# A change to a kernel

A Trainium2 kernel in Tile. Each change is traced through the code before it is run; then its result is given, and at the end why.

## The inputs

From the reference program:

~~~python
D_MODEL = 1024
BATCH = 1
SEQ = 512
DEPTH = 1
D_CONV = D_MODEL // 2
CONV_WIDTH = 31
GROUP_DIM = 64
N_HEADS = 8
N_KV_HEADS = 2
HEAD_DIM = 64
D_ATTN = N_HEADS * HEAD_DIM
D_KV = N_KV_HEADS * HEAD_DIM
WINDOW = 128
BLOCK = 128
D_IN = 2 * D_CONV + D_ATTN + 2 * D_KV
N_GROUPS = 4
EXPERTS_PER_GROUP = 8
N_EXPERTS = N_GROUPS * EXPERTS_PER_GROUP
TOP_K = 2
D_EXPERT = D_MODEL // 4
ALPHA = (2.0 * DEPTH) ** 0.25
BETA = (8.0 * DEPTH) ** -0.25
EPS = 1e-5
NEG_INF = -1e30
kernel_name = "hymba_conformer_swa_sink_hmoe_deepnorm_adaln"
_drawn_inputs = setup_inputs
def setup_inputs(seed: int = 0) -> dict:
    key = jax.random.key(seed)
    ks = jax.random.split(key, 32)
    L, D = DEPTH, D_MODEL
    nrm = lambda k, shp, s: jax.random.normal(k, shp, jnp.float32) * s
    col_scale = jnp.concatenate([
        jnp.full((2 * D_CONV,), BETA), jnp.ones((D_ATTN + D_KV,)), jnp.full((D_KV,), BETA)])
    return {
        "x": nrm(ks[0], (BATCH, SEQ, D), 1.0),
        "c": nrm(ks[1], (BATCH, D), 1.0),
        "w_ada": nrm(ks[2], (L, D, 6 * D), 0.5 * D ** -0.5),
        "b_ada": nrm(ks[3], (L, 6 * D), 0.02),
        "w_in": nrm(ks[4], (L, D, D_IN), D ** -0.5) * col_scale,
        "b_in": nrm(ks[5], (L, D_IN), 0.02),
        "conv_w": nrm(ks[6], (L, CONV_WIDTH, D_CONV), CONV_WIDTH ** -0.5),
        "conv_b": nrm(ks[7], (L, D_CONV), 0.02),
        "conv_ln_g": 1.0 + nrm(ks[8], (L, D_CONV), 0.02),
        "conv_ln_b": nrm(ks[9], (L, D_CONV), 0.02),
        "conv_out_g": 1.0 + nrm(ks[10], (L, D_CONV), 0.02),
        "sinks": nrm(ks[11], (L, N_HEADS), 0.5),
        "attn_out_g": 1.0 + nrm(ks[12], (L, D_ATTN), 0.02),
        "w_out": nrm(ks[13], (L, D_CONV + D_ATTN, D), (D_CONV + D_ATTN) ** -0.5 * BETA),
        "b_out": nrm(ks[14], (L, D), 0.02),
        "ln1_g": 1.0 + nrm(ks[15], (L, D), 0.02),
        "ln1_b": nrm(ks[16], (L, D), 0.02),
        "w_router_group": nrm(ks[17], (L, D, N_GROUPS), D ** -0.5),
        "b_router_group": nrm(ks[18], (L, N_GROUPS), 0.01),
        "w_router_expert": nrm(ks[19], (L, D, N_EXPERTS), D ** -0.5),
        "b_router_expert": nrm(ks[20], (L, N_EXPERTS), 0.01),
        "w_gate": nrm(ks[21], (L, N_EXPERTS, D, D_EXPERT), D ** -0.5 * BETA),
        "w_up": nrm(ks[22], (L, N_EXPERTS, D, D_EXPERT), D ** -0.5 * BETA),
        "w_down": nrm(ks[23], (L, N_EXPERTS, D_EXPERT, D), D_EXPERT ** -0.5 * BETA),
        "ln2_g": 1.0 + nrm(ks[24], (L, D), 0.02),
        "ln2_b": nrm(ks[25], (L, D), 0.02),
    }
def setup_inputs(seed=0):
    import zlib
    import numpy as np
    out = dict(_drawn_inputs(seed))
    spreads = {}
    factors = {'b_ada': 4.806,
     'b_in': 5.545,
     'conv_b': 7.882,
     'conv_ln_g': 8.0,
     'conv_ln_b': 8.0,
     'conv_out_g': 8.0,
     'sinks': 8.0,
     'attn_out_g': 8.0,
     'b_out': 8.0,
     'ln1_g': 2.848,
     'ln1_b': 2.85,
     'w_router_group': 4.556,
     'b_router_group': 8.0,
     'w_router_expert': 4.519,
     'b_router_expert': 8.0,
     'w_gate': 4.15,
     'w_up': 3.991,
     'w_down': 4.012,
     'ln2_g': 2.859,
     'ln2_b': 2.806}
    for name, (base, spread) in spreads.items():
        noise = np.random.default_rng([zlib.crc32(name.encode()), seed]).standard_normal(out[name].shape)
        drawn = base * np.exp(spread * noise) if base else spread * noise
        out[name] = __import__('jax').numpy.asarray(drawn.astype(out[name].dtype))
    for name, factor in factors.items():
        out[name] = (out[name] * factor).astype(out[name].dtype)
    return out
~~~

## The kernel

This version passes the check below. Parts that the changes do not touch are left out, as marked.

~~~python
from contextlib import ExitStack
import concourse.bass as bass
import concourse.tile as tile
from concourse import mybir
from concourse.masks import make_identity
from concourse._compat import with_exitstack
F32 = mybir.dt.float32
F32R = mybir.dt.float32r
BF = mybir.dt.bfloat16
F16 = mybir.dt.float16
I32 = mybir.dt.int32
U32 = mybir.dt.uint32
# ... lines 13 to 16 left out
P = 128
SEQ = 512
D = 1024
NB = 4
KD = 8
# ... lines 22 to 30 left out
def hymba_block(ctx, tc, x, c, w_ada, b_ada, w_in, b_in, conv_w, conv_b, conv_ln_g, conv_ln_b,
                conv_out_g, sinks, attn_out_g, w_out, b_out, ln1_g, ln1_b, w_rg, b_rg, w_re, b_re,
# ... lines 33 to 37 left out
    dbg = dbg or {}
    def pool(name, bufs=1, **kw):
        return ctx.enter_context(tc.tile_pool(name=name, bufs=bufs, **kw))
    cst = pool("cst")
    ringG = pool("ringG")
    grp = [ringG.tile([P, 8192], F32, name=f"grp{i}") for i in range(2)]
    dram = pool("dram", space=bass.MemoryType.DRAM)
    ps1 = ExitStack()
    ps = ps1.enter_context(tc.tile_pool(name="ps", bufs=1, space=bass.MemoryType.PSUM))
    mid = ExitStack()
    pm_ = mid.enter_context(tc.tile_pool(name="mid", bufs=1))
    p1 = ExitStack()
    ph = p1.enter_context(tc.tile_pool(name="ph", bufs=1, side="right"))
    pc1 = p1.enter_context(tc.tile_pool(name="cst1", bufs=1, side="right"))
    inp = ExitStack()
    pi = inp.enter_context(tc.tile_pool(name="inp", bufs=1, side="right"))
    def psA(name):
        return ps.tile([P, 512], F32, tag="A", name=name, bufs=4)
    def psB(name):
        return ps.tile([P, 512], F32, tag="B", name=name, bufs=2)
    def pstp(name):
# ... lines 59 to 66 stand in the diff
    class InOrder:
        def matmul(self, *a, **kw):
            return tc.keep_in_program_order(nc.tensor.matmul(*a, **kw))
        def transpose(self, *a, **kw):
            return tc.keep_in_program_order(nc.tensor.transpose(*a, **kw))
    T = InOrder()
    class Ring:
        def __init__(self, chunks):
            self.ck, self.n, self.todo, self.out, self.end = chunks, len(chunks), [], 0, 0
        def push(self, key, load):
            self.todo.append((key, load))
            self.pump()
        def pump(self):
            while self.todo and self.out < self.end + self.n:
                key, load = self.todo.pop(0)
                i = self.ck[self.out % self.n]
                ck[key] = grp[i // 4][:, i % 4 * 2048:(i % 4 + 1) * 2048]
                load(ck[key])
                self.out += 1
        def done(self, n=1):
            self.end += n
            self.pump()
    ck = {}
    RW, RS = Ring((0, 1, 2)), Ring((4, 5, 6, 3, 7))
    stc = k2("stc")[0:24, 0:P]
    stg = k2("stg")[0:64, 0:P]
    V.memset(stg, 0.0)
    xacc = pc1.tile([P, NB, D], F32, name="xacc")
# ... lines 95 to 120 left out
    cws = k2("cws")[0:TAPS, :]
    later_load(cws, conv_w[0])
    bm = pc1.tile([P, 2, 512], F32, tag="bm", name="bm")
    G.memset(bm, 0.0)
    for s in (1, 2):
        later_load(bm[0:P:32, s - 1, :], b_ada[s * 2048:(s + 1) * 2048].rearrange("(j n) -> j n", j=4))
    sinkb = pc1.tile([P, 8], F32, name="sinkb")
    later_load(sinkb, bcast(sinks[0], P))
    brb = pc1.tile([P, 40], F32, name="brb")
    V.memset(brb[:, 4:8], -3e38)
    later_load(brb[:, 0:4], bcast(b_rg[0], P))
    later_load(brb[:, 8:40], bcast(b_re[0], P))
    wr = pc1.tile([P, KD, 40], F32, name="wr")
# ... lines 134 to 136 left out
    l1g = pc1.tile([P, KD], F32, name="l1g")
    later_load(l1g, ln1_g[0].rearrange("(p k) -> p k", k=KD))
    l1b = pc1.tile([P, KD], F32, name="l1b")
    later_load(l1b, ln1_b[0].rearrange("(p k) -> p k", k=KD))
    def load_ada0(i, h):
        def go(t):
            src = w_ada[4 * h * P:4 * (h + 1) * P, 0:2048].rearrange("(kk p) (v q n) -> p kk v q n", kk=4, v=2, q=4)
            tv = t.rearrange("p (kk v n) -> p kk v n", kk=4, v=2)
            for kk in range(4):
                nc.sync.dma_start(tv[:, kk], src[:, kk, :, i, :])
# ... lines 147 to 149 left out
    def load_in(c0, c1=None):
        def go(t):
            tv = t.rearrange("p (k c) -> p k c", k=KD)
            if c1 is None:
                nc.sync.dma_start(tv, w_in[:, c0:c0 + 256].rearrange("(k p) c -> p k c", p=P))
            else:
                for s, c_ in enumerate((c0, c1)):
                    nc.sync.dma_start(tv[:, :, s * P:(s + 1) * P], w_in[:, c_:c_ + P].rearrange("(k p) c -> p k c", p=P))
# ... lines 158 to 160 left out
    def load_quarter(i):
        cs = slice(i * 256, (i + 1) * 256)
        def load_x():
            nc.sync.dma_start(xacc[:, :, cs], x[:, cs].rearrange("(b p) n -> p b n", p=P))
# ... lines 165 to 170 left out
        for g in range(2):
            tv = ck["u", g].rearrange("p (k c) -> p k c", k=KD)[:, 2 * i:2 * i + 2, :]
            nc.sync.dma_start(tv, w_in[cs, g * DC:g * DC + 256].rearrange("(k p) c -> p k c", p=P))
# ... lines 174 to 179 left out
    identb = pc1.tile([P, P], BF, name="identb")
    G.tensor_copy(identb, ident)
    sel = pc1.tile([P, 1], F32, name="sel")
    V.tensor_reduce(sel, ident[:, 0:P:32], axis=AX.X, op=ALU.add)
    bd = pc1.tile([P, P], F32, name="bd")
# ... lines 185 to 187 left out
    gsc = pc1.tile([P, 1], F32, name="gsc")
    V.memset(gsc, 1.0)
    V.memset(gsc[0:64, :], 1.0 / ALPHA)
    on512 = pc1.tile([P, P], F32, name="on512")
    V.memset(on512, 1.0 / DC)
    onesb = pc1.tile([P, P], BF, name="onesb")
    V.memset(onesb, 1.0)
    triu = pc1.tile([P, P], BF, name="triu")
    G.affine_select(out=triu, in_=onesb, pattern=[[1, P]], compare_op=ALU.is_gt, fill=0.0,
                    base=0, channel_multiplier=-1)
    maskf = k2("maskf")[:, 0:256]
    V.memset(maskf, 0.0)
    G.affine_select(out=maskf[:, 0:128], in_=maskf[:, 0:128], pattern=[[1, P]],
                    compare_op=ALU.is_gt, fill=BIGN, base=0, channel_multiplier=-1)
    G.affine_select(out=maskf[:, 128:256], in_=maskf[:, 128:256], pattern=[[-1, P]],
                    compare_op=ALU.is_ge, fill=BIGN, base=0, channel_multiplier=1)
    maskb = pc1.tile([P, 256], BF, name="maskb")
    G.tensor_copy(maskb, maskf)
    iota1 = cst.tile([P, 800], F16, name="iota1")
    G.iota(iota1, pattern=[[1, 800]], base=0, channel_multiplier=0, allow_small_or_imprecise_dtypes=True)
    iota0 = pc1.tile([P, 32], F32, name="iota0")
    G.iota(iota0, pattern=[[1, 32]], base=0, channel_multiplier=0, allow_small_or_imprecise_dtypes=True)
    epst = pc1.tile([P, 1], F32, name="epst")
# ... lines 211 to 213 left out
    s4 = pc1.tile([P, NB, 2, 4], F32, name="s4")
    for k in range(2):
        G.iota(s4[:, :, k, 0], pattern=[[P, NB]], base=1, channel_multiplier=1, allow_small_or_imprecise_dtypes=True)
    tp = pstp("tp_stc")
    T.transpose(tp[:, 0:24], stc, ident[0:24, 0:24])
    colc = pc1.tile([P, 24], F32, name="colc")
    V.tensor_copy(colc, tp[:, 0:24])
    sil = pc1.tile([P, KD], F32, name="sil")
    S.activation(sil, colc[:, 0:KD], AF.Sigmoid)
    V.tensor_mul(sil, sil, colc[:, 0:KD])
    crep = pc1.tile([P, KD, 32], F32, tag="crep", name="crep")
    V.tensor_copy(crep, sil[:, :, None].to_broadcast([P, KD, 32]))
    bsc1 = pc1.tile([P, KD], F32, name="bsc1")
    V.tensor_scalar(bsc1, colc[:, 16:24], 1.0, None, op0=ALU.add)
    col = pc1.tile([P, 64], F32, name="col")
    cw = pc1.tile([P, NB, 32], F32, name="cw")
# ... lines 230 to 240 left out
    xT = ph.tile([P, KD, SEQ], F32, tag="b16", name="xT", bufs=1)
    def x_t(k):
        tp = pstp("tp_x")
        for b in range(NB):
            T.transpose(tp[:, b * P:(b + 1) * P], xacc[:, b, k * P:(k + 1) * P], ident)
        (V.tensor_copy if k % 2 else S.copy)(xT[:, k, :], tp)
    def ada0(acc, i, h):
        t = ck["a0", i, h].rearrange("p (kk n) -> p kk n", kk=4)
# ... lines 249 to 252 left out
    sh1 = pc1.tile([P, KD], F32, name="sh1")
    sc1 = pc1.tile([P, KD], F32, name="sc1")
    def finish0(acc, i):
        ms = pi.tile([P, 512], F32, tag="ms0", name="ms0")
# ... lines 257 to 260 left out
        ks = slice(2 * i, 2 * i + 2)
        V.tensor_add(sc1[:, ks], pc[:, 2:4], bsc1[:, ks])
        V.tensor_add(sh1[:, ks], pc[:, 0:2], colc[:, 8 + 2 * i:10 + 2 * i])
    hh = pi.tile([P, KD, SEQ], F32R, name="hh")
    hl = pi.tile([P, KD, SEQ], F32R, name="hl")
    def h_hi(k):
        if k % 2:
            V.tensor_scalar(hh[:, k, :], xT[:, k, :], sc1[:, k:k + 1], sh1[:, k:k + 1], op0=ALU.mult, op1=ALU.add)
        else:
            S.activation(hh[:, k, :], xT[:, k, :], AF.Identity, bias=sh1[:, k:k + 1], scale=sc1[:, k:k + 1])
    def h_lo(k):
        V.tensor_scalar(xT[:, k, :], xT[:, k, :], sc1[:, k:k + 1], sh1[:, k:k + 1], op0=ALU.mult, op1=ALU.add)
# ... lines 273 to 276 left out
    vt = pm_.tile([P, NB, P], F32, name="vt")
    units = []
    def src_u(g, half):
        if g < 2:
            return lambda: [ck["u", half].rearrange("p (k c) -> p k c", k=KD)[:, :, g * P:(g + 1) * P]]
        return lambda: [ck["u", g].rearrange("p (k c) -> p k c", k=KD)[:, :, half * P:(half + 1) * P]]
    def src_q(j):
        return lambda: [ck["q", s].rearrange("p (k c) -> p k c", k=KD)[:, :, j * 64:(j + 1) * 64] for s in range(2)]
    def src_kv(half):
        return lambda: [ck["kv",].rearrange("p (k c) -> p k c", k=KD)[:, :, half * P:(half + 1) * P]]
    def split(u, a):
        srcs = units[u][1]()
        hi, lo = [pi.tile([P, 512], F32R, tag="w2", name=n, bufs=8).rearrange("p (k c) -> p k c", k=4)
                  for n in ("whi", "wlo")]
        w = P // len(srcs)
        for i, src in enumerate(srcs):
            cs = slice(i * w, (i + 1) * w)
# ... lines 294 to 299 left out
    def split4(u, i):
        src = units[u][1]()[0][:, 2 * i:2 * i + 2, :]
        t = pi.tile([P, 512], F32R, tag="w2", name="w4", bufs=8).rearrange("p (s k c) -> p s k c", s=2, k=2)
        S.activation(t[:, 0], src, AF.Copy)
        G.tensor_sub(t[:, 1], src, t[:, 0].bitcast(F32))
# ... lines 305 to 316 left out
    def conv_groups(gs):
        yac, yps, left = {}, {}, [NPT * len(gs)]
        def v(g, j):
            if j == 0:
                yac[g] = pstp("yac")
                V.tensor_scalar(yac[g], vp[:, g, 0:SEQ], cw[:, g, 0:1], C("cb", g), op0=ALU.mult, op1=ALU.add)
            else:
                V.scalar_tensor_tensor(yac[g], vp[:, g, j:j + SEQ], cw[:, g, j:j + 1], yac[g],
                                       op0=ALU.mult, op1=ALU.add)
        def p(g, j):
            left[0] -= 1
            if j == 1:
                yps[g] = pm_.tile([P, SEQ], F32, tag="yp", name="yp", bufs=2)
                S.activation(yps[g], vp[:, g, j:j + SEQ], AF.Copy, scale=cw[:, g, j:j + 1])
                return
            t = pm_.tile([P, SEQ], F32, tag="yt", name="yt", bufs=2)
            S.activation(t, vp[:, g, j:j + SEQ], AF.Copy, scale=cw[:, g, j:j + 1])
            G.tensor_tensor(yps[g], yps[g], t, op=ALU.add)
        def m(g):
            while left[0]:
                ptaps.pop(0)()
            V.tensor_tensor(y[:, g, :], yac[g], yps[g], op=ALU.add)
# ... lines 339 to 346 left out
    held = {}
    def post_ua(g, acc):
        held[g] = acc
    def post_ub(g, acc):
        sg = pm_.tile([P, 512], F32, tag="sg", name="sg", bufs=2)
        S.activation(sg, acc, AF.Sigmoid, bias=C("bu", 4 + g))
        V.scalar_tensor_tensor(vp[:, g, 30:], held[g], C("bu", g), sg, op0=ALU.add, op1=ALU.mult)
# ... lines 354 to 363 left out
    def post_v(acc):
        vT = pm_.tile([P, 512], F32, tag="sg", name="vT", bufs=2)
# ... lines 366 to 368 left out
    def v_t():
        tp = pstp("tp_v")
        for b in range(NB):
# ... lines 372 to 382 left out
    def later():
        for s in (1, 2):
            acc = psB(f"ada{s}")
            ms = bm[:, s - 1, :]
            for k in range(KD):
                t = ck["a", s, k]
# ... lines 389 to 393 left out
            if s == 1:
                V.scalar_tensor_tensor(ms, acc, gsc, ms, op0=ALU.mult, op1=ALU.add)
# ... lines 396 to 428 left out
    def warm(n):
        if n:
            T.matmul(pstp("warm")[:, 0:n], on512, bm[:, 0, 0:n], start=True, stop=True)
# ... lines 432 to 460 left out
    G.tensor_scalar(bm[0:64, 0, :], bm[0:64, 0, :], 1.0 / ALPHA, None, op0=ALU.mult)
    y = ph.tile([P, KD, SEQ], F32, tag="b16", name="y", bufs=1)
# ... lines 463 to 485 left out
    pr0 = rws.enter_context(tc.tile_pool(name="rows0", bufs=1, side="right", reuse_waits="tile"))
    row = {}
    att = ExitStack()
    pa_ = att.enter_context(tc.tile_pool(name="att", bufs=1, reuse_waits="tile"))
    def load_wo(o):
        def go(t):
            tv = t.rearrange("p (k c) -> p k c", k=2)
            if o < 2:
                nc.sync.dma_start(tv, w_out[o * 256:(o + 1) * 256, :].rearrange("(k p) c -> p k c", p=P))
            else:
                wv = w_out[512:1024, :].rearrange("(s j c) n -> s c j n", s=2, j=4)
                for s in range(2):
                    nc.sync.dma_start(tv[s * 64:(s + 1) * 64], wv[s][:, 2 * (o - 2):2 * (o - 1), :])
        return go
    for o in (2, 3, 0, 1):
        RS.push(("wo", o), load_wo(o))
# ... lines 502 to 504 left out
    def rstd(pm, nm, rt=None, bias=epst):
        if rt is None:
            rt = pa_.tile([P, 512], F32, tag="t2", name=nm, bufs=4)
        S.activation(rt, pm, AF.Ln, **({} if bias is None else {"bias": bias}))
        S.activation(rt, rt, AF.Exp, scale=-0.5)
        return rt
    sinkj = pc1.tile([P, 8], F32, name="sinkj")
    V.tensor_copy(sinkj.rearrange("p (h s j) -> p h s j", h=2, s=2), sinkb.rearrange("p (s h j) -> p h s j", s=2, h=2))
    st_ = {}
    def keys(b):
        k0 = 0 if b else 1
        return k0, slice((b - 1 + k0) * P, (b + 1) * P)
    def scores(b, h):
        k0, ks = keys(b)
        mb = maskb[:, None, k0 * P:].to_broadcast([P, 2, 256 - k0 * P])
# ... lines 520 to 522 left out
        for j in range(2):
            for s in range(2):
                r = slice(s * 64, (s + 1) * 64)
# ... lines 526 to 528 left out
    def maxima(b, h):
        k0 = keys(b)[0]
        if h == 0:
            st_[b, "ex"] = pa_.tile([P, 4, 2, 256], F32, tag="ex", name="ex", bufs=2)
            st_[b, "s"] = [pa_.tile([P, 8], F32, tag=n, name=n, bufs=3) for n in ("nm", "es", "rs")]
        nm, es, rs = st_[b, "s"]
        hs = slice(4 * h, 4 * h + 4)
        for s in range(2):
            V.tensor_reduce(nm[:, 4 * h + 2 * s:4 * h + 2 * s + 2], st_[b, h][s][:, :, k0 * P:], axis=AX.X, op=ALU.max)
        V.scalar_tensor_tensor(nm[:, hs], nm[:, hs], 0.125, sinkj[:, hs], op0=ALU.mult, op1=ALU.max)
        V.tensor_sub(es[:, hs], sinkj[:, hs], nm[:, hs])
        V.tensor_scalar(nm[:, hs], nm[:, hs], -1.0, None, op0=ALU.mult)
# ... lines 541 to 549 left out
    def denominators(b):
        nm, es, rs = st_[b, "s"]
        V.tensor_add(rs, rs, es)
        V.scalar_tensor_tensor(rs, rs, EPS, rs, op0=ALU.mult, op1=ALU.mult)
    def weights_t(b):
        k0 = keys(b)[0]
        ex = st_[b, "ex"]
        for kt in range(k0, 2):
            for s in range(2):
# ... lines 559 to 561 left out
                pT = pa_.tile([P, 512], F32, tag="pT", name="pT", bufs=4)
                (V.tensor_copy if s or b == 2 else S.copy)(pT, tp)
                st_[b, kt, s] = pT
    def values(b):
        k0 = keys(b)[0]
        po = psB("po")
        for kt in range(k0, 2):
            for s in range(2):
                T.matmul(po[s * 64:(s + 1) * 64, :], vt[:, b - 1 + kt, s * 64:(s + 1) * 64], st_[b, kt, s],
                         start=kt == k0, stop=kt == 1, tile_position=(0, s * 64))
        sq = pa_.tile([P, 512], F32, tag="t2", name="sqa", bufs=4)
        S.activation(sq, po, AF.Square)
        st_[b, "o"] = po, sq
    def att_rms(b, rt=None):
# ... lines 576 to 578 left out
        for j in range(4):
            for s in range(2):
                q = 4 * (j // 2) + 2 * s + j % 2
                T.matmul(pm[s * 64:(s + 1) * 64, j * P:(j + 1) * P], den[:, q:q + 1].to_broadcast([P, 64]), ident,
                         start=False, stop=j == 3, tile_position=(0, s * 64), skip_group_check=True)
        st_[b, "r"] = rstd(pm, "rta", rt, None)
    def att_out(b):
        po, rt = st_[b, "o"][0], st_[b, "r"]
        for j in range(4):
            js = slice(j * P, (j + 1) * P)
            V.scalar_tensor_tensor(yA[:, j, b * P:(b + 1) * P], po[:, js], C("ag", j), rt[:, js],
                                   op0=ALU.mult, op1=ALU.mult)
    cv = {}
    def conv_sum(src, eng):
        t = pa_.tile([P, 512], F32, tag="t2", name="cs", bufs=4)
        eng.tensor_tensor(t, src[:, 0, 0:512], src[:, 1, 0:512], op=ALU.add)
        for g in range(2, 4):
            eng.tensor_tensor(t, t, src[:, g, 0:512], op=ALU.add)
# ... lines 597 to 603 left out
    def conv_var():
        pv = pstp("lnv")
        for g in range(4):
            T.matmul(pv, on512, vp[:, g, 0:512], start=g == 0, stop=g == 3)
        cv["r"] = rstd(pv, "rc")
# ... lines 609 to 620 left out
    def conv_rms():
# ... lines 622 to 625 left out
        for g in range(4):
            rt = rstd(pms[g], "rtr")
            V.scalar_tensor_tensor(y[:, g, :], y[:, g, :], C("cog", g), rt, op0=ALU.mult, op1=ALU.mult)
# ... lines 629 to 636 left out
    side = [
        lambda: None,
        lambda: denominators(0),
        lambda: (conv_sum(y, G), step(2), weights_t(0), conv_mean(), conv_centre()),
# ... lines 641 to 644 left out
    for t in range(6):
# ... lines 646 to 650 left out
        if t == 0:
            row["g1"] = pr0.tile([P, D], F32, tag="rw", name="rg1")
            nc.sync.dma_start(row["g1"], bcast(flat[0, 0:1024], P))
# ... lines 654 to 656 left out
    sh2 = pc1.tile([P, KD], F32, name="sh2")
    sc2 = pc1.tile([P, KD], F32, name="sc2")
# ... lines 659 to 662 left out
    csb = pc1.tile([P, 40], F32, name="csb")
    V.tensor_scalar(sc2, sc2, 1.0, None, op0=ALU.add)
# ... lines 665 to 667 left out
    def router_rows():
        pl = pstp("tp_rb")
        for i, c_ in enumerate((Bc, Gc)):
            for k in range(KD):
                T.matmul(pl[0:1, i * 40:(i + 1) * 40], c_[:, k:k + 1], wr[:, k, :], start=k == 0, stop=k == KD - 1)
        rw2 = pc1.tile([1, 80], F32, name="rw2")
        V.tensor_scalar(rw2, pl[0:1, 0:80], float(DC), None, op0=ALU.mult)
        return rw2
    def router_bias(rw2):
        pl = pstp("tp_rc")
        T.matmul(pl[:, 0:80], on512[0:1, :], rw2, start=True, stop=True)
        V.tensor_add(brb, brb, pl[:, 0:40])
        V.tensor_copy(csb, pl[:, 40:80])
        V.tensor_mul(wr, wr, Gc[:, :, None].to_broadcast([P, KD, 40]))
    weights_t(2)
    denominators(2)
    att_rms(1)
    conv_squares2()
    values(2)
    att_out(1)
    rw2 = router_rows()
# ... lines 689 to 704 stand in the diff
    W = {}
    loads = [(q, i) for q in range(8) for i in range(3)]
    nld = [0]
    def load_group(t, q, i, eng=None):
        eng = eng or nc.sync
        if i < 2:
            t = t.rearrange("p (j m k f) -> p j m (k f)", j=4, m=2, k=4)
            for m, w in enumerate((w_gate, w_up)):
                wv = w.rearrange("(j q) (p k) f -> q p j k f", q=8, k=KD)[q, :, :, 4 * i:4 * i + 4, :].rearrange("p j k f -> p j (k f)")
                for h in range(2):
                    eng.dma_start(t[:, 2 * h:2 * h + 2, m], wv[:, 2 * h:2 * h + 2])
            return t.rearrange("p j m (k f) -> p j m k f", k=4)
        t = t.rearrange("p (k j n) -> p k j n", k=2, j=4)
        wd = w_down.rearrange("(j q) (k p) n -> q k p j n", q=8, p=P)[q]
        for k in range(2):
            for h in range(2):
                eng.dma_start(t[:, k, 2 * h:2 * h + 2], wd[k, :, 2 * h:2 * h + 2])
        return t
    def emit_loads(upto):
        while nld[0] < min(upto, len(loads)):
            q, i = loads[nld[0]]
            W[q, i] = load_group(ring[nld[0] % NR], q, i)
            nld[0] += 1
    emit_loads(1)
    xhd = dram.tile([SEQ, D], F32, name="xhd")
    accd = dram.tile([SEQ, D], F32, name="accd")
    Aall = pc1.tile([P, NB, 32], BF, name="Aall")
    def small(nm, n, dt=F32):
        return pr.tile([P, n], dt, tag=f"s_{nm}{n}", name=nm, bufs=2 if nm in ("mv", "ve", "nmr", "st", "dd") else 1)
    sx = {}
    def oproj(b, hf, mids={}):
        if hf == 0:
            sx[b, "st"] = small("st", 12)
            sx[b, "xh"] = yst[0] if b == NB - 1 else pr.tile([P, D], F32, name=f"xh{b}")
        po = psA("po")
        for i, k in enumerate([4, 5, 6, 7, 0, 1, 2, 3]):
            if i in mids:
                mids[i]()
# ... lines 743 to 750 stand in the diff
        V.bn_aggr(mv, sx[b, "st"])
        ve = small("ve", 1)
        V.tensor_scalar(ve, mv[:, 1:2], EPS / ALPHA ** 2, None, op0=ALU.add)
        rst = small(f"rst{b}", 1)
        G.tensor_tensor(rst, ve, mhalf, op=ALU.pow)
        nmr = small("nmr", 1)
        V.scalar_tensor_tensor(nmr, mv[:, 0:1], -1.0, rst, op0=ALU.mult, op1=ALU.mult)
        lgb = small(f"lgb{b}", 40)
        V.scalar_tensor_tensor(lgb, csb, nmr, brb, op0=ALU.mult, op1=ALU.add)
        sx[b, "n"] = rst, nmr, lgb
    def normal(b):
        xh = sx[b, "xh"]
        S.activation(xh, xh, AF.Identity, bias=sx[b, "n"][1], scale=sx[b, "n"][0])
# ... lines 764 to 770 stand in the diff
        xh = sx[b, "xh"]
        if hf == 0:
            sx[b, "xhT"] = pr.tile([P, KD, P], F32, tag="xhT", name="xhT")
        tp = pstp("tp_h")
        for q in range(4):
            T.transpose(tp[:, q * P:(q + 1) * P], xh[:, (4 * hf + q) * P:(4 * hf + q + 1) * P], ident)
        S.copy(sx[b, "xhT"][:, 4 * hf:4 * hf + 4, :].rearrange("p k t -> p (k t)"), tp)
    def logits(b, ks=range(KD)):
        for k in ks:
            T.matmul(pls[:, b, :], sx[b, "xhT"][:, k, :], wr[:, k, :], start=k == 0, stop=k == KD - 1)
    rt_ = {}
    def choose(bs):
        n = len(bs)
        b0 = bs[0]
        lg = small("lg", 40 * n).rearrange("p (b c) -> p b c", b=n)
        for i, b in enumerate(bs):
            V.scalar_tensor_tensor(lg[:, i, :], pls[:, b, :], sx[b, "n"][0], sx[b, "n"][2], op0=ALU.mult, op1=ALU.add)
        g8 = small("g8", 8 * n).rearrange("p (b c) -> p b c", b=n)
        gi = small("gi", 8 * n, U32).rearrange("p (b c) -> p b c", b=n)
        for i in range(n):
            V.max(out=g8[:, i, :], in_=lg[:, i, 0:8])
        for i in range(n):
            V.max_index(gi[:, i, :], g8[:, i, :], lg[:, i, 0:8])
# ... lines 794 to 796 left out
        V.tensor_tensor(om, iota0[:, None, 0:4].to_broadcast([P, n, 4]), gf[:, :, None].to_broadcast([P, n, 4]),
                        op=ALU.not_equal)
        em = small("em", 32 * n).rearrange("p (b c) -> p b c", b=n)
        for i in range(n):
            V.scalar_tensor_tensor(em[:, i, :].rearrange("p (g e) -> p g e", g=4),
                                   om[:, i, :, None].to_broadcast([P, 4, 8]), BIGN,
                                   lg[:, i, 8:40].rearrange("p (g e) -> p g e", g=4), op0=ALU.mult, op1=ALU.add)
# ... lines 804 to 809 left out
        ef = small("ef", 2 * n)
        V.tensor_copy(ef.rearrange("p (b k) -> p b k", b=n), ei[:, :, 0:2])
        E = Eall[:, 2 * b0:2 * (b0 + n), :]
        V.tensor_tensor(E, iota0[:, None, :].to_broadcast([P, 2 * n, 32]), ef[:, :, None].to_broadcast([P, 2 * n, 32]),
                        op=ALU.is_equal)
        Ev = E.rearrange("p (b k) e -> p b k e", k=2)
        V.tensor_add(Aall[:, b0:b0 + n, :], Ev[:, :, 0, :], Ev[:, :, 1, :])
        dd = small("dd", 6 * n).rearrange("p (b c) -> p b c", b=n)
        V.tensor_sub(dd[:, :, 0:4], lg[:, :, 0:4], g8[:, :, 0:1].to_broadcast([P, n, 4]))
        V.tensor_sub(dd[:, :, 4:6], e8[:, :, 0:2], e8[:, :, 0:1].to_broadcast([P, n, 2]))
        rt_[b0] = dd
    def exps(b):
        S.activation(rt_[b], rt_[b], AF.Exp)
    def rank(bs):
        for b in bs:
            T.matmul(prk[:, b, :], triu, Aall[:, b, :], start=True, stop=b == 0, skip_group_check=True)
            for bb in range(b):
                T.matmul(prk[:, b, :], onesb, Aall[:, bb, :], start=False, stop=bb == b - 1, skip_group_check=True)
    def first_slots(bs):
        n = len(bs)
        b0 = bs[0]
# ... lines 831 to 837 stand in the diff
        V.tensor_tensor(R, iota0[:, None, :].to_broadcast([P, 2 * n, 32]), rk[:, :, None].to_broadcast([P, 2 * n, 32]),
                        op=ALU.is_equal)
        Lt = Ltok[:, 2 * b0:2 * (b0 + n), :]
        V.tensor_tensor(Lt, E, s4[:, b0:b0 + n, :, 0].rearrange("p b k -> p (b k)")[:, :, None]
                        .to_broadcast([P, 2 * n, 32]), op=ALU.mult)
    def slots0(bs):
        for b in bs:
            for k in range(2):
                c = 2 * b + k
                for j in range(4):
                    T.matmul(psl[j * 32:(j + 1) * 32, 0:8], R32[:, c, :], Ltok[:, c, 8 * j:8 * j + 8],
                             start=c == 0, stop=c == 7, tile_position=(0, j * 32), skip_group_check=True)
    def gates(bs):
        n = len(bs)
        b0 = bs[0]
        dd = rt_[b0]
        gs = small("gs", n)
        V.tensor_reduce(gs, dd[:, :, 0:4], axis=AX.X, op=ALU.add)
        es = small("es", n)
        V.tensor_reduce(es, dd[:, :, 4:6], axis=AX.X, op=ALU.add)
        V.tensor_mul(es, es, gs)
        V.reciprocal(es, es)
        w2 = s4[:, b0:b0 + n, :, 3]
        V.tensor_mul(w2, dd[:, :, 4:6], es[:, :, None].to_broadcast([P, n, 2]))
        V.tensor_copy(s4[:, b0:b0 + n, :, 1].bitcast(F32R), w2)
        V.tensor_sub(s4[:, b0:b0 + n, :, 2], w2, s4[:, b0:b0 + n, :, 1])
    def tables(b):
        L = pr.tile([P, 2, 32], F32, tag="L", name="L", bufs=2)
        V.tensor_tensor(L, Eall[:, 2 * b:2 * b + 2, :], s4[:, b, :, 3:4].to_broadcast([P, 2, 32]), op=ALU.mult)
        def products():
            for k in range(2):
                c = 2 * b + k
                for j in range(4):
                    T.matmul(psl[j * 32:(j + 1) * 32, 8:16], R32[:, c, :], L[:, k, 8 * j:8 * j + 8],
                             start=False, stop=c == 7, tile_position=(0, j * 32), skip_group_check=True)
        return products
    def first_rows(bs):
        n = len(bs)
        cs = slice(2 * bs[0], 2 * (bs[0] + n))
# ... lines 877 to 883 stand in the diff
        V.tensor_add(OH[:, bs[0]:bs[0] + n, :], ov[:, :, 0, :], ov[:, :, 1, :])
    def gather0(b, ks=range(KD)):
        for k in ks:
            T.matmul(xg0[k // 4][:, (k % 4) * P:(k % 4 + 1) * P], sx[b, "xh"][:, k * P:(k + 1) * P], OH[:, b, :],
                     start=b == 0 and k % 4 == 0, stop=b == NB - 1, skip_group_check=True)
    rtt = pc1.tile([P, D], F32, tag="bm", name="rtt")
    OH = rtt[:, 0:512].rearrange("p (b s) -> p b s", b=NB)
    Eall = rtt[:, 512:768].rearrange("p (c e) -> p c e", e=32)
    R32 = rtt[:, 768:1024].rearrange("p (c e) -> p c e", e=32)
# ... lines 893 to 898 stand in the diff
    pcn = psm[:, 128:160]
    pls = psm[:, 192:352].rearrange("p (b c) -> p b c", b=NB)
    scores_maxima(6)
    exponentials(3, 0)
    oproj(0, 1, {4: lambda: transposed(0, 0)})
    scores_maxima(7)
    exponentials(3, 1)
    moments(0)
    denominators(3)
    done = {}
    def tabs(b):
        if b >= 0:
# ... lines 911 to 916 stand in the diff
        oproj(b, 0, {3: lambda: (transposed(b - 1, 1), weights_t(3) if b == 1 else None, residual1(0) if b == 2 else None),
                     6: lambda: (logits(b - 1), normal(b - 1), residual1(b - 1) if b > 1 else None)})
        if b == 1:
            values(3)
        choose([b - 1])
        exps(b - 1)
        oproj(b, 1, {1: lambda: tabs(b - 2), 4: lambda: transposed(b, 0), 6: lambda: (
            rank([b - 1]), first_slots([b - 1]), first_rows([b - 1]), logits(b, range(4)) if b == NB - 1 else None)})
        if b == 1:
            att_rms(3)
            att_out(3)
            att.close()
            mid.close()
            ringB = pool("ringB", reuse_waits="tile")
            ring.append(ringB.tile([P, 8192], F32, name="grpB"))
            xgb = ringB.tile([P, D], F32, name="xgb")
            xgx = [ringB.tile([P, D], F32, name=f"xgx{i}") for i in range(2)]
            lbr = xgx[1]
            yst = [ringB.tile([P, D], F32, name=f"ys{i}") for i in range(2)]
            nc.sync.dma_start(lbr, bcast(ln1_b[0], P))
            nc.sync.dma_start(yst[1], bcast(ln1_g[0], P))
            emit_loads(2)
            psl = psA("psl")[:, 0:32]
            for t in (xgb, xgx[0]):
                G.memset(t, 0.0)
        moments(b)
    def spread(pb, r, n):
        for j in range(4):
            i = 8 * r + 4 * n + j
            T.matmul(pb[:, j * P:(j + 1) * P], ident[0:16, i:i + 1].to_broadcast([16, P]), rws4, start=j == 0, stop=j == 3,
                     skip_group_check=True)
        return pb
    xg0 = [psA("xg0"), psA("xg1")]
    gather0(0, range(4))
    transposed(3, 1)
    gather0(0, range(4, KD))
    logits(3, range(4, KD))
    ring.append(grp[1])
    emit_loads(3)
    normal(3)
    choose([3])
    pbs = [spread(pstp("pb"), 0, n) for n in range(2)]
    gather0(1)
    gather0(2, range(4))
    rank([3])
    gather0(2, range(4, KD))
    exps(3)
    S.preload_act_table_set("silu_and_others")
# ... lines 965 to 971 stand in the diff
    for k in range(KD):
        src = xg0[k // 4][:, (k % 4) * P:(k % 4 + 1) * P]
        if k < 4:
            V.tensor_scalar(xt0[:, k, :], src, Gc[:, k:k + 1], Bc[:, k:k + 1], op0=ALU.mult, op1=ALU.add)
        else:
            S.activation(xt0[:, k, :], src, AF.Identity, bias=Bc[:, k:k + 1], scale=Gc[:, k:k + 1])
    g2r = cst.tile([P, D], F32, name="g2r")
    for n in range(2):
        S.activation(g2r[:, n * 512:(n + 1) * 512], pbs[n], AF.Copy, scale=1.0 / ALPHA)
    done[2] = tables(2)
    gates([3])
    done[3] = tables(3)
    Lq = cst.tile([P, 8, 4, 8], F32R, name="Lq")
    V.tensor_tensor(Lq, Eq[:, :, None, :].to_broadcast([P, 8, 4, 8]),
                    s4.rearrange("p b k a -> p (b k) a")[:, :, :, None].to_broadcast([P, 8, 4, 8]), op=ALU.mult)
    gu0 = psA("gu0")
    def gate_up0(ks):
        for k in ks:
            for j in range(4):
                T.matmul(gu0[j * 32:(j + 1) * 32, :], xt0[:, k, j * 32:(j + 1) * 32], W[0, k // 4][:, j, :, k % 4, :],
# ... lines 992 to 995 left out
    for b in range(NB):
        T.matmul(pcn, onesb, Aall[:, b, :], start=b == 0, stop=b == NB - 1, skip_group_check=True)
    gate_up0(range(2, KD))
    NS = 8 + 8 * NU
    tk = cst.tile([P, NS], F32, name="tk")
    gt = cst.tile([P, NS], F32, name="gt")
    idx = cst.tile([P, NS], I32, name="idx")
    ixf = cst.tile([P, NS], F32, name="ixf")
    def index(c0, c1):
        cs = slice(c0, c1)
        ix = ixf[:, 0:c1 - c0]
        V.tensor_scalar(ix, tk[:, cs], 0.0, NOSLOT, op0=ALU.is_equal, op1=ALU.mult)
        V.scalar_tensor_tensor(tk[:, cs], tk[:, cs], -1.0, ix, op0=ALU.add, op1=ALU.add)
        V.tensor_copy(idx[:, cs], tk[:, cs])
    V.tensor_copy(tk[:, 0:8], psl[:, 0:8])
    index(0, 8)
    kf = cst.tile([P, 32], F32, name="kf")
    V.tensor_scalar(kf, pcn, 32.5, None, op0=ALU.is_gt)
    for lim in (160.5, 288.5, 416.5):
        V.scalar_tensor_tensor(kf, pcn, lim, kf, op0=ALU.is_gt, op1=ALU.add)
    X = cst.tile([P, 5, 8], F32, name="X")
# ... lines 1017 to 1023 stand in the diff
    V.scalar_tensor_tensor(rq, rkall, 31.5, rq, op0=ALU.is_gt, op1=ALU.mult)
    V.scalar_tensor_tensor(rq, rq, 128.0, rkall, op0=ALU.mult, op1=ALU.add)
    rws.close()
    p1.close()
    ringC = pool("ringC", side="right", reuse_waits="tile")
    ring += [ringC.tile([P, 8192], F32, name=f"grpC{i}") for i in range(2)]
    assert len(ring) == NR
    mo = pool("mo", side="right", reuse_waits="tile")
    emit_loads(NR)
    def gather(col, t):
        G.indirect_dma_start(out=t, out_offset=None, in_=xhd,
                             in_offset=bass.IndirectOffsetOnAxis(ap=idx[:, col:col + 1], axis=0),
                             bounds_check=SEQ - 1, oob_is_err=False)
    def scatter(col, t):
        G.indirect_dma_start(out=accd, out_offset=bass.IndirectOffsetOnAxis(ap=idx[:, col:col + 1], axis=0),
                             in_=t, in_offset=None, bounds_check=SEQ - 1, oob_is_err=False, compute_op=ALU.add)
    gather(1, xgb)
    def ab(name):
        return mo.tile([P, FE], F32, tag="ab", name=name, bufs=3)
    py0 = [psA("py0") for n in range(2)]
    def unit_table(c, pt, g0, n, R):
        V.tensor_scalar(R[:, 0:n * P], iota1[:, 32 + g0 * P:32 + (g0 + n) * P], rq[:, c:c + 1], None, op0=ALU.is_equal)
        T.matmul(pt, Lq[:, c].rearrange("p a q -> p (a q)"), R[:, 0:n * P], start=c == 0, stop=c == 7, skip_group_check=True)
    def unit_slots(tab, pt, px, g0, n):
# ... lines 1048 to 1050 left out
        pv = px.rearrange("p (g a q) -> p g a q", a=4, q=8)
        cs = slice(8 + 8 * g0, 8 + 8 * (g0 + n))
        V.tensor_copy(tk[:, cs].rearrange("p (g q) -> p g q", q=8), pv[:, :, 0, :])
        index(cs.start, cs.stop)
        gv = gt[:, cs].rearrange("p (g q) -> p g q", q=8)
        V.tensor_copy(gv, pv[:, :, 1, :])
        V.tensor_add(gv, gv, pv[:, :, 2, :])
    ptab = psB("ptab")[0:32, 0:2 * P]
    Rt = mo.tile([P, D], F32, tag="xtx", name="Rt", bufs=2).bitcast(F32R).rearrange("p (i n) -> p i n", i=4)
# ... lines 1060 to 1068 left out
    G.tensor_tensor(yst[1].rearrange("t (p k) -> t p k", k=KD), sx[NB - 1, "xh"].rearrange("t (k p) -> t p k", p=P),
                    yst[1].rearrange("t (p k) -> t p k", k=KD), op=ALU.mult)
    G.tensor_tensor(yst[1], yst[1], lbr, op=ALU.add)
    nc.sync.dma_start(accd[SEQ - P:SEQ, :], yst[1])
# ... lines 1073 to 1089 left out
    V.tensor_tensor(l3.rearrange("p (g j q) -> p g j q", g=NU, j=3), X[:, None, 1:4, :].to_broadcast([P, NU, 3, 8]),
                    iota1[:, 0:NU, None, None].to_broadcast([P, NU, 3, 8]), op=ALU.is_le)
    V.tensor_reduce(lf[:, 8:56].rearrange("p (g q) -> p g q", q=8), l3.rearrange("p (g j q) -> p g q j", g=NU, j=3),
                    axis=AX.X, op=ALU.add)
# ... lines 1094 to 1098 left out
    def to_xt(xg, ps_, xt):
        for hf in range(2):
            tp = ps_("tp_g")
            for q in range(4):
                T.transpose(tp[:, q * P:(q + 1) * P], xg[:, (4 * hf + q) * P:(4 * hf + q + 1) * P], ident)
            for q in range(4):
                k = 4 * hf + q
                if hf:
                    S.activation(xt[:, k, :], tp[:, q * P:(q + 1) * P], AF.Identity, bias=Bc[:, k:k + 1],
                                 scale=Gc[:, k:k + 1])
                else:
                    V.tensor_scalar(xt[:, k, :], tp[:, q * P:(q + 1) * P], Gc[:, k:k + 1], Bc[:, k:k + 1],
                                    op0=ALU.mult, op1=ALU.add)
        return xt
    def unit_xt(xg, ps_):
        return to_xt(xg, ps_, mo.tile([P, D], F32, tag="xtx", name="xtx", bufs=2).rearrange("p (k n) -> p k n", k=KD))
    nys = [1]
    def scaled(pys, gate, ys=None):
        if ys is None:
            nys[0] += 1
            ys = yst[nys[0] % 2]
        for n in range(2):
            fs = slice(n * 512, (n + 1) * 512)
            V.scalar_tensor_tensor(ys[:, fs], pys[n], gate, g2r[:, fs], op0=ALU.mult, op1=ALU.mult)
# ... lines 1123 to 1130 left out
    def psR(name):
        return pe.tile([P, 512], F32, tag="r", name=name, bufs=7)
    def act(gu):
        a = ab("ab")
        for h in range(2):
            hs = slice(h * P, (h + 1) * P)
# ... lines 1137 to 1140 left out
        at = mo.tile([P, 2, P], F32, tag=tag, name=tag)
# ... lines 1142 to 1156 left out
        at = act_t(a, "at")
# ... lines 1158 to 1163 left out
    def rest():
        def w(q, i):
            if (q, i) not in got:
                got[q, i] = load_group(ring[(4, 0, 4)[i]], q, i, G)
# ... lines 1168 to 1208 left out
    for q in range(8):
# ... lines 1210 to 1234 left out
        if last:
            downs(q, u)
            accv = ring[0][:, 0:4096].rearrange("p (b n) -> p b n", b=NB)
            ln2r = ring[4][:, 0:2 * D].rearrange("p (i n) -> p i n", i=2)
            for b in range(NB):
                nc.sync.dma_start(accv[:, b, :], accd[b * P:(b + 1) * P, :])
            for i, src in enumerate((ln2_g[0], ln2_b[0])):
                nc.sync.dma_start(ln2r[:, i, :], bcast(src, P))
# ... lines 1243 to 1259 left out
    def f_add(b, n):
        fs = slice(n * 512, (n + 1) * 512)
        G.tensor_tensor(accv[:, b, fs], accv[:, b, fs], ln2r[:, 1, fs], op=ALU.add)
        nc.sync.dma_start(out[b * P:(b + 1) * P, fs], accv[:, b, fs])
# ... lines 1264 to 1270 left out
    for b in range(NB):
        if b < NB - 1:
# ... lines 1273 to 1279 left out
        V.tensor_scalar(ve, mv[:, 1:2], EPS / ALPHA ** 2, None, op0=ALU.add)
        rst = f_small(1)
        G.tensor_tensor(rst, ve, mhalf, op=ALU.pow)
        t = accv[:, b, :]
        for n in range(2):
            fs = slice(n * 512, (n + 1) * 512)
            V.scalar_tensor_tensor(t[:, fs], pcs[b][n], mv[:, 0:1], ln2r[:, 0, fs], op0=ALU.subtract, op1=ALU.mult)
        if b < NB - 1:
            for n in range(2):
                fs = slice(n * 512, (n + 1) * 512)
                S.activation(t[:, fs], t[:, fs], AF.Copy, scale=rst)
                f_add(b, n)
        else:
            for n in range(2):
                fs = slice(n * 512, (n + 1) * 512)
                V.scalar_tensor_tensor(t[:, fs], t[:, fs], rst, ln2r[:, 1, fs], op0=ALU.mult, op1=ALU.add)
                nc.sync.dma_start(out[b * P:(b + 1) * P, fs], t[:, fs])
# ... lines 1297 to 1305 left out
_INS = ['x', 'c', 'w_ada', 'b_ada', 'w_in', 'b_in', 'conv_w', 'conv_b', 'conv_ln_g', 'conv_ln_b',
        'conv_out_g', 'sinks', 'attn_out_g', 'w_out', 'b_out', 'ln1_g', 'ln1_b', 'w_router_group',
# ... lines 1308 to 1326 left out
~~~

## The check

Each version is built for the chip and then run in the instruction-level simulator with its race detector on. The run must end, and the outputs must be finite and agree with the reference within bounds. A version can fail by a data race, a semaphore race, a deadlock, NaN or inf, wrong values, a read of memory that it has not written, or a refusal by the build. The simulator fills memory that was never written with NaN and refuses most reads of bytes that still belong to an earlier tile. Tile gives a tile its slot at its first write; tiles of one tag take their slots in the order in which the code first writes them, while other ready work may be reordered; a deadlock over slots is found when the kernel is built.

## Change 1, to the kernel above

~~~diff
--- before.py
+++ after.py
@@ -59,8 +59,10 @@
         return ps.tile([P, 512], F32, tag="tp", name=name, bufs=2)
     def w4(name, dt=F32):
         return pr.tile([P, D], dt, tag="w4", name=name, bufs=4)
-    def k2(name, dt=F32):
-        return ph.tile([P, 512], dt, tag="k2", name=name, bufs=3)
+    def k2(name):
+        return pi.tile([P, 512], F32, tag="k2", name=name, bufs=3)
+    def k1(name):
+        return ph.tile([P, 256], F32, tag="k1", name=name, bufs=3)
     def bcast(ap, n):
         return bass.AP(tensor=ap.tensor, offset=ap.offset, ap=[[0, n]] + [list(a) for a in ap.ap])
     V, S, G = nc.vector, nc.scalar, nc.gpsimd
@@ -689,16 +691,16 @@
     conv_rms()
     router_bias(rw2)
     att_rms(2)
-    row["bo"] = pc1.tile([P, D], F32, tag="bm", name="rbo")
+    row["bo"] = pr0.tile([P, D], F32, name="rbo")
     nc.sync.dma_start(row["bo"], bcast(b_out[0], P))
-    for o in (2, 3, 0, 1):
-        t = ck["wo", o].rearrange("p (k n) -> p k n", k=2)
-        G.tensor_tensor(t, t, row["g1"][:, None, :].to_broadcast([P, 2, D]), op=ALU.mult)
-    G.tensor_tensor(row["bo"], row["bo"], row["g1"], op=ALU.mult)
-    for b in range(NB):
-        G.tensor_tensor(xacc[:, b, :], xacc[:, b, :], row["bo"], op=ALU.add)
-    row["lg"] = pr0.tile([P, D], F32, tag="rw", name="rlg")
-    nc.sync.dma_start(row["lg"], bcast(ln1_g[0], P))
+    for n in range(2):
+        fs = slice(n * 512, (n + 1) * 512)
+        G.tensor_tensor(row["bo"][:, fs], row["bo"][:, fs], row["g1"][:, fs], op=ALU.mult)
+    def biased(b):
+        for n in range(2):
+            fs = slice(n * 512, (n + 1) * 512)
+            G.tensor_tensor(xacc[:, b, fs], xacc[:, b, fs], row["bo"][:, fs], op=ALU.add)
+    biased(0)
     wo = [ck["wo", i // 2][:, (i % 2) * D:(i % 2 + 1) * D].rearrange("p (c k) -> p c k", k=KD) for i in range(KD)]
     pr = rws.enter_context(tc.tile_pool(name="rows", bufs=1, side="right", reuse_waits="tile"))
     ring = [grp[0]]
@@ -743,8 +745,10 @@
             T.matmul(po.rearrange("t (c k) -> t c k", k=4), y[:, k, b * P:(b + 1) * P], wo[k][:, :, 4 * hf:4 * hf + 4],
                      start=i == 0, stop=i == KD - 1)
         xv = sx[b, "xh"].rearrange("t (k p) -> t p k", p=P)[:, :, 4 * hf:4 * hf + 4]
+        pv = po.rearrange("t (c k) -> t c k", k=4)
+        V.tensor_tensor(pv, pv, row["g1"].rearrange("t (p k) -> t p k", k=KD)[:, :, 4 * hf:4 * hf + 4], op=ALU.mult)
         tv = xacc[:, b, :].rearrange("t (p k) -> t p k", k=KD)[:, :, 4 * hf:4 * hf + 4]
-        V.tensor_tensor(xv, po.rearrange("t (c k) -> t c k", k=4), tv, op=ALU.add)
+        V.tensor_tensor(xv, pv, tv, op=ALU.add)
         V.bn_stats(sx[b, "st"][:, hf * 6:(hf + 1) * 6], sx[b, "xh"][:, hf * 512:(hf + 1) * 512])
     def moments(b):
         mv = small("mv", 2)
@@ -764,7 +768,7 @@
         nc.sync.dma_start(xhd[b * P:(b + 1) * P, :], xh)
     def residual1(b):
         xh, tv = sx[b, "xh"].rearrange("t (k p) -> t p k", p=P), xacc[:, b, :].rearrange("t (p k) -> t p k", k=KD)
-        G.tensor_tensor(tv, xh, row["lg"].rearrange("t (p k) -> t p k", k=KD), op=ALU.mult)
+        G.tensor_tensor(tv, xh, yst[1].rearrange("t (p k) -> t p k", k=KD), op=ALU.mult)
         G.tensor_tensor(xacc[:, b, :], xacc[:, b, :], lbr, op=ALU.add)
         nc.sync.dma_start(accd[b * P:(b + 1) * P, :], xacc[:, b, :])
     def transposed(b, hf):
@@ -831,7 +835,7 @@
         E = Eall[:, 2 * b0:2 * (b0 + n), :]
         Ev = E.rearrange("p (b k) e -> p b k e", k=2)
         rk = rkall[:, 2 * b0:2 * (b0 + n)]
-        rt = k2("rt")[:, 0:64 * n].rearrange("p (b k e) -> p b k e", b=n, k=2)
+        rt = k1("rt")[:, 0:64 * n].rearrange("p (b k e) -> p b k e", b=n, k=2)
         V.tensor_mul(rt, Ev, prk[:, b0:b0 + n, None, :].to_broadcast([P, n, 2, 32]))
         V.tensor_reduce(rk, rt.rearrange("p b k e -> p (b k) e"), axis=AX.X, op=ALU.add)
         R = R32[:, 2 * b0:2 * (b0 + n), :]
@@ -877,7 +881,7 @@
         if n > 2:
             first_rows(bs[:2])
             return first_rows(bs[2:])
-        o2 = k2("o2")[:, 0:256 * n].rearrange("p (c j r) -> p c j r", j=4, r=32)
+        o2 = k1("o2")[:, 0:256 * n].rearrange("p (c j r) -> p c j r", j=4, r=32)
         V.tensor_tensor(o2, Eall[:, cs, :].rearrange("p c (j q) -> p c j q", q=8)[:, :, :, 0:1].to_broadcast([P, 2 * n, 4, 32]),
                         R32[:, cs, None, :].to_broadcast([P, 2 * n, 4, 32]), op=ALU.mult)
         ov = o2.rearrange("p (b k) j r -> p b k (j r)", k=2)
@@ -893,6 +897,7 @@
     Ltok = pc1.tile([P, KD, 32], F32, tag="crep", name="Ltok")
     rkall = pr.tile([P, 2 * NB], F32, name="rkall")
     oproj(0, 0)
+    biased(1)
     att_out(2)
     psm = psB("psm")
     prk = psm[:, 0:128].rearrange("p (b e) -> p b e", b=NB)
@@ -911,6 +916,8 @@
             slots0([b])
             done[b]()
     for b in range(1, NB):
+        if b < NB - 1:
+            biased(b + 1)
         if b > 1:
             gates([b - 2])
             done[b - 2] = tables(b - 2)
@@ -965,7 +972,7 @@
     first_slots([3])
     first_rows([3])
     gates([2])
-    Eq = k2("Eq")[:, 0:64].rearrange("p (c q) -> p c q", c=8)
+    Eq = k1("Eq")[:, 0:64].rearrange("p (c q) -> p c q", c=8)
     V.tensor_reduce(Eq, Eall.rearrange("p c (j q) -> p c q j", j=4), axis=AX.X, op=ALU.add)
     gather0(3)
     xt0 = cst.tile([P, KD, P], F32, name="xt0")
@@ -1017,7 +1024,7 @@
     V.memset(X[:, 0, :], 0.0)
     for j in range(4):
         V.tensor_add(X[:, j + 1, :], X[:, j, :], kf[:, 8 * j:8 * j + 8])
-    xe_ = k2("xe")[:, 0:256].rearrange("p (c e) -> p c e", c=8)
+    xe_ = k1("xe")[:, 0:256].rearrange("p (c e) -> p c e", c=8)
     V.tensor_mul(xe_, Eall, X[:, 0:4, :].rearrange("p j q -> p (j q)")[:, None, :].to_broadcast([P, 8, 32]))
     rq = cst.tile([P, 8], F32, name="rq")
     V.tensor_reduce(rq, xe_, axis=AX.X, op=ALU.add)
~~~

### Trace

1. The hunks, in order.
   - `k2` loses `dt` and moves from `ph` to `pi`, still [P,512] F32, 3 buffers. New `k1` is in `ph`: [P,256] F32, 3 buffers.
   - `row["bo"]` moves from `pc1` tag "bm" to `pr0` under its own name. The in-place scaling of the four `ck["wo", o]` chunks goes. `bo*g1` is done in halves. The loop over all `xacc` blocks becomes `biased(b)`, with only `biased(0)` called there. `row["lg"]` and its DMA go.
   - `oproj` gains an in-place PSUM multiply of `po` by `row["g1"]`; the add now reads `pv`.
   - `residual1` reads `yst[1]` instead of `row["lg"]`.
   - `rt`, `o2`, `Eq` and `xe` come from `k1`.
   - `biased(1)` follows `oproj(0, 0)`; `biased(b + 1)` opens the loop trips with `b < NB - 1`.

2. Does any printed `k2` call outlive `pi`, or pass a dtype? The remaining calls are `stc`, `stg`, `cws` and `maskf`, all made after `pi = inp.enter_context(...)` and all without `dt`. `stc` is consumed by `T.transpose(tp[:, 0:24], stc, ...)`, `maskf` by `G.tensor_copy(maskb, maskf)`. The readers of `stg` and `cws` are in left-out lines, as is the closing of `inp`. Four tiles over three buffers, in the same order as before, so the slot waits of this tag do not change shape. Every printed late user was moved to `k1`.

3. Do the `k1` tiles hold what is sliced? `rt` takes 64*n and `o2` 256*n. `first_slots` and `first_rows` are called with `[b - 1]` and `[3]`, so n = 1: 64 and 256 columns of 256. `o2` for n = 2 would need 512, but no printed call has two blocks. `Eq` takes 64, and `xe` takes exactly 256 (8 by 32).
   Slots: rt0, o2_0, rt1, o2_1, rt2, o2_2, rt3, o2_3, Eq, xe go to 0,1,2,0,1,2,0,1,2,0. `xe` displaces rt3, whose last reader is the `tensor_reduce` into `rk`, already issued. `Eq` in slot 2 displaces o2_2, read by the `V.tensor_add` into `OH`. `Eq` itself survives until `Lq` reads it. All are used before `p1.close()`.

4. Space. `ph` changes by -6 KiB + 3 KiB and `pi` by +6 KiB, so the input phase grows 3 KiB. In the rows phase `ph` is 3 KiB smaller and `pr0` holds `g1` and `rbo` as 4 + 4 KiB instead of one shared 4 KiB, a growth of 1 KiB. The left-out allocations prevent a total, so no printed line shows an overflow, though both growths remain open as risks.

5. The "bm" tag of `pc1` had bm, rbo, rtt on one buffer. Now rtt follows bm directly. Does rtt wait for a reader that comes later? rtt's first write is `E` in `choose([0])`. Any read of `bm` after the old rbo DMA would already have been behind a displaced tile, and that DMA stood earlier than `choose`. The printed readers of `bm` (`later`, `warm`) are defined well above. No new wait forms a cycle.

6. Does `rbo`, without a tag, share a slot with another `pr0` tile? `pr.tile([P, D], F32, name=f"xh{b}")` uses the same form with a subscript target, and xh0 to xh2 live together there on `bufs=1`, so the name makes the tag. `row["g1"]` keeps tag "rw". Formerly `rlg` replaced it; that tile is gone, so among printed tiles none takes g1's slot. Its last reader is now `oproj(3, 1)`, before `rws.close()`.

7. Is the factor still applied to the right columns? Before, `t * g1[:, None, :]` scaled column n of every `wo` row by g1[n]. `wo[k]` views columns as n = 8c + k, and `oproj` selects k in 4*hf .. 4*hf+3, so `po[t, (c,k)]` is column 8c + 4hf + k. The new factor is `row["g1"].rearrange("t (p k) -> t p k", k=KD)[:, :, 4*hf:4*hf+4]`, that is g1[8p + 4hf + k]. For hf = 1, c = 5, k = 2 both give 46. g1 is constant over the contraction and broadcast over partitions, so scaling the sum equals scaling the weights up to rounding. `bo*g1` is still added separately, via `xacc`, so the bias is scaled once.

8. Is the new Vector instruction legal? `V.tensor_tensor(pv, pv, g1 view, mult)` has one PSUM input, one SBUF input and an fp32 PSUM output. The Trainium skill's PSUM page allows VectorE one PSUM tensor input and 4-byte writes, and keeps the has_written bits out of Vector's reach; no further accumulation follows, since k = 7 carries `stop`. Input and output are the same pattern, so there is no shifted overlap.
   The next `V.tensor_tensor(xv, pv, tv)` reads what its neighbour wrote. The VectorE page warns that the DRAIN does not make such a read safe. Both are tracked tile accesses, outside any critical section, so Tile puts the dependency in; the matmul before them is ordered the same way.

9. Is each `xacc` block biased once before its reader?
   - Block 0: `biased(0)`, then `oproj(0, *)`.
   - Block 1: `biased(1)` after `oproj(0, 0)`, before the loop's `oproj(1, 0)`.
   - b = 1 calls `biased(2)`, b = 2 calls `biased(3)`, b = 3 calls none. Blocks 2 and 3 are therefore ready one trip before `oproj(2, 0)` and `oproj(3, 0)`.
   `residual1` overwrites blocks 0 to 2 only after their `oproj`. `bo` is multiplied by g1 once per half, and the two halves cover 1024 columns. GpSimd touches only SBUF here.

10. `residual1` and `yst[1]`: is it written and still ln1_g? At b = 1, after `oproj(1, 1)`, `yst` is made and `nc.sync.dma_start(yst[1], bcast(ln1_g[0], P))` is issued. Calls: b = 2 gives `residual1(0)` at mid 3 and `residual1(1)` at mid 6; b = 3 gives `residual1(2)`. All come after that DMA. Block 3's xh is `yst[0]`, not `yst[1]`. `yst[1]` is overwritten only by the later `G.tensor_tensor(yst[1]...)`, which wants ln1_g too; `scaled` comes after that. `lbr` comes from the same pool and was already awaited by this GpSimd sequence, so no new cycle arises.

11. Removing the GpSimd scaling of the wo chunks removes one writer; matmuls now depend on the load DMAs directly. Could `emit_loads(1)` into `grp[0]` overwrite chunk 3 of the RS ring before `oproj` reads it? The `oproj` reads and that load stand in the same relative order as before, and this passing version read the scaled values there, so no live wo chunk lies in the overwritten part. The change neither moves a chunk nor a load.

12. No step reaches a failure. The riskiest new access is `residual1`'s read of `yst[1]`, closed by the ln1_g DMA at b = 1 and the first call at b = 2. The new g1 multiply is closed by the matching column map. What remains is the unformed space total and unseen `k2` users. The forecast is a pass.

Verdict before the run: it passes the check (chance of passing: 83 in 100).

### Result

The version passed the check. It also gave the right result on a Trainium2 chip.

## Why change 1 passed

A near version deadlocked:

~~~text
DeadlockException: Deadlock detected!
Tile rtt_1616 (needed by I-1796, InstTensorTensor from kernel.py::815) is waiting for a slot of tag 'bm' of pool 'cst1' (bufs=1); all of that tag's slots are held by rbo_1600.
If the tiles on a line above must be live at the same time, raise bufs= for their tag or give some of them another tag.
  line 1328, in kernel: with tile.TileContext(nc, **TCK) as tc:
~~~

From that version to this one:

~~~diff
--- before.py
+++ after.py
@@ -60,6 +60,8 @@
     def w4(name, dt=F32):
         return pr.tile([P, D], dt, tag="w4", name=name, bufs=4)
-    def k2(name, dt=F32):
-        return ph.tile([P, 512], dt, tag="k2", name=name, bufs=3)
+    def k2(name):
+        return pi.tile([P, 512], F32, tag="k2", name=name, bufs=3)
+    def k1(name):
+        return ph.tile([P, 256], F32, tag="k1", name=name, bufs=3)
     def bcast(ap, n):
         return bass.AP(tensor=ap.tensor, offset=ap.offset, ap=[[0, n]] + [list(a) for a in ap.ap])
@@ -690,5 +692,5 @@
     router_bias(rw2)
     att_rms(2)
-    row["bo"] = pc1.tile([P, D], F32, tag="bm", name="rbo")
+    row["bo"] = pr0.tile([P, D], F32, name="rbo")
     nc.sync.dma_start(row["bo"], bcast(b_out[0], P))
     for n in range(2):
@@ -834,5 +836,5 @@
         Ev = E.rearrange("p (b k) e -> p b k e", k=2)
         rk = rkall[:, 2 * b0:2 * (b0 + n)]
-        rt = k2("rt")[:, 0:64 * n].rearrange("p (b k e) -> p b k e", b=n, k=2)
+        rt = k1("rt")[:, 0:64 * n].rearrange("p (b k e) -> p b k e", b=n, k=2)
         V.tensor_mul(rt, Ev, prk[:, b0:b0 + n, None, :].to_broadcast([P, n, 2, 32]))
         V.tensor_reduce(rk, rt.rearrange("p b k e -> p (b k) e"), axis=AX.X, op=ALU.add)
@@ -880,5 +882,5 @@
             first_rows(bs[:2])
             return first_rows(bs[2:])
-        o2 = k2("o2")[:, 0:256 * n].rearrange("p (c j r) -> p c j r", j=4, r=32)
+        o2 = k1("o2")[:, 0:256 * n].rearrange("p (c j r) -> p c j r", j=4, r=32)
         V.tensor_tensor(o2, Eall[:, cs, :].rearrange("p c (j q) -> p c j q", q=8)[:, :, :, 0:1].to_broadcast([P, 2 * n, 4, 32]),
                         R32[:, cs, None, :].to_broadcast([P, 2 * n, 4, 32]), op=ALU.mult)
@@ -971,5 +973,5 @@
     first_rows([3])
     gates([2])
-    Eq = k2("Eq")[:, 0:64].rearrange("p (c q) -> p c q", c=8)
+    Eq = k1("Eq")[:, 0:64].rearrange("p (c q) -> p c q", c=8)
     V.tensor_reduce(Eq, Eall.rearrange("p c (j q) -> p c q j", j=4), axis=AX.X, op=ALU.add)
     gather0(3)
@@ -1023,5 +1025,5 @@
     for j in range(4):
         V.tensor_add(X[:, j + 1, :], X[:, j, :], kf[:, 8 * j:8 * j + 8])
-    xe_ = k2("xe")[:, 0:256].rearrange("p (c e) -> p c e", c=8)
+    xe_ = k1("xe")[:, 0:256].rearrange("p (c e) -> p c e", c=8)
     V.tensor_mul(xe_, Eall, X[:, 0:4, :].rearrange("p j q -> p (j q)")[:, None, :].to_broadcast([P, 8, 32]))
     rq = cst.tile([P, 8], F32, name="rq")
~~~

The weak place is the single buffer of tag "bm" in `pc1`. Its last tile, `rtt`, is first written by `V.tensor_tensor(E, ...)` in `choose([0])`, at loop trip b = 1. In the near version `rbo` still held that buffer, while the trips already called `biased(b + 1)`. `biased(2)` precedes `choose([0])`, but `biased(3)`, which also reads `row["bo"]`, comes at b = 2, after it. The message says this: `rtt_1616` waits for a "bm" slot held by `rbo_1600`.

The message does not name the rest of the cycle. Likely it runs through `moments(1)`: its GpSimd `pow` precedes `biased(3)`, and needs `oproj(1, 1)`, whose TensorE stream includes `rank([0])`, which reads `Aall`, computed from `E`.

`row["bo"] = pr0.tile([P, D], F32, name="rbo")` removes the wait: `rtt` now follows `bm` itself, and `rbo` may live to `biased(3)`. In the original kernel the loop over all four `xacc` blocks ended `rbo` before `choose([0])`.

The `k2`/`k1` split likely makes room: `ph` shrinks by 3 KiB against 4 KiB more in `pr0`. No run tests `rbo` in `pr0` without it.

The deciding rule, that a slot frees only after its tile's last access, comes from the message and the code.

The trace in hindsight. The forecast was right. Step 5 decided it: it took `rbo` out of the "bm" sequence and identified the `E` write in `choose([0])` as the first write of `rtt`. It did not say that `biased(3)`, listed in step 9, reads `rbo` after that write, so the danger of the old placement was closed without being described. One detail of step 8 is false: `stop` is set at `i == KD - 1`, where k is 3, not at k = 7; the accumulation still ends before the multiply, so the step's conclusion stands. Step 5's list of the printed readers of `bm` leaves out `G.tensor_scalar(bm[0:64, 0, :], ...)`, which also stands above the old `rbo` DMA, so its conclusion stands too. The slot sequence in step 3, column 46 in step 7 and the 3 KiB and 1 KiB growths in step 4 recount correctly. Steps 2, 4 and 11 rested partly on left-out lines, and step 6 inferred the tag from the name. The pass settles that the space sufficed, that no unseen `k2` user broke, and that `rbo` and `xh{b}` found slots.

To carry over. When the reads of a tile are spread over later loop trips, check whether the next tile of its single-buffer tag is first written before the last of those reads, and whether that read can be reached without the write.
